# A change to a kernel

A Trainium2 kernel in raw Bass. Each change is traced through the code before it is run; then its result is given, and at the end why.

## The inputs

From the reference program:

~~~python
D_MODEL = 1024
BATCH = 1
SEQ = 512
DEPTH = 1
S5_GROUPS = 16
S5_GROUP_DIM = 16
S5_WIDTH = S5_GROUPS * S5_GROUP_DIM
S5_STATE = 64
S5_DT_MIN = 1e-3
S5_DT_MAX = 1e-1
MLSTM_HEADS = 4
MLSTM_HEAD_DIM = 96
MLSTM_WIDTH = MLSTM_HEADS * MLSTM_HEAD_DIM
MLSTM_CHUNK = 128
CONV_WIDTH = 4
FOX_HEADS = 6
FOX_HEAD_DIM = 64
FOX_WIDTH = FOX_HEADS * FOX_HEAD_DIM
FOX_BLOCK = 128
N_BRANCHES = 3
FFN_HIDDEN = -(-8 * D_MODEL // (3 * 256)) * 256
EPS = 1e-6
IN_SIZES = (S5_WIDTH,
            MLSTM_WIDTH,
            MLSTM_WIDTH,
            MLSTM_WIDTH,
            MLSTM_HEADS,
            MLSTM_HEADS,
            FOX_WIDTH,
            FOX_WIDTH,
            FOX_WIDTH,
            FOX_HEADS,
            N_BRANCHES * D_MODEL)
N_IN = S5_WIDTH + 3 * MLSTM_WIDTH + 2 * MLSTM_HEADS + 3 * FOX_WIDTH + FOX_HEADS + N_BRANCHES * D_MODEL
kernel_name = 'hybrid_s5_mlstm_fox_adaln'
~~~

The reference program's inputs, by name, type and shape:

~~~text
x: float32 [1, 512, 1024]
c: float32 [1, 1024]
mod_w: float32 [1, 1024, 6144]
mod_b: float32 [1, 6144]
norm1_g: float32 [1, 1024]
norm2_g: float32 [1, 1024]
w_in: float32 [1, 1024, 5646]
b_in: float32 [1, 5646]
s5_a_re: float32 [1, 16, 64]
s5_a_im: float32 [1, 16, 64]
s5_log_dt: float32 [1, 16]
s5_b_re: float32 [1, 16, 64, 16]
s5_b_im: float32 [1, 16, 64, 16]
s5_c_re: float32 [1, 16, 16, 64]
s5_c_im: float32 [1, 16, 16, 64]
s5_d: float32 [1, 256]
s5_w_glu: float32 [1, 256, 256]
mlstm_conv_w: float32 [1, 4, 384]
mlstm_conv_b: float32 [1, 384]
mlstm_wq: float32 [1, 4, 96, 96]
mlstm_wk: float32 [1, 4, 96, 96]
mlstm_norm_g: float32 [1, 384]
w_up_s5: float32 [1, 256, 1024]
w_up_mlstm: float32 [1, 384, 1024]
w_up_fox: float32 [1, 384, 1024]
w_out: float32 [1, 1024, 1024]
ffn_w1: float32 [1, 1024, 2816]
ffn_w3: float32 [1, 1024, 2816]
ffn_w2: float32 [1, 2816, 1024]
final_g: float32 [1024]
~~~

## The kernel

This version passes the check below. Parts that the changes do not touch are left out, as marked.

~~~python
import math
from contextlib import ExitStack
import concourse.bass as bass
from concourse import mybir
F32 = mybir.dt.float32
F32R = mybir.dt.float32r
I32 = mybir.dt.int32
ALU = mybir.AluOpType
ACT = mybir.ActivationFunctionType
AX = mybir.AxisListType
P = 128
D = 1024
KB = D // P
L = 512
# ... lines 15 to 20 left out
MH, MD = 4, 96
MW = MH * MD
FH, FD = 6, 64
FW = FH * FD
# ... lines 25 to 33 left out
OFF_MF = OFF_MI + MH
OFF_FQ = OFF_MF + MH
# ... lines 36 to 56 left out
def bcast(ap, n):
    return ap.unsqueeze(2).broadcast_to([ap.shape[0], ap.shape[1], n])
def build(nc, x, c, mod_w, mod_b, norm1_g, norm2_g, w_in, b_in, a_re, a_im, log_dt, b_re, b_im,
# ... lines 60 to 62 left out
    with es:
        base = (nc.sbuf_base + 127) // 128 * 128
        KiB = 1024
        def at(name, shape, dt, kib):
            return nc.alloc_sbuf_tensor_at(name, shape, dt, offset=base + int(kib * KiB))
# ... lines 68 to 77 left out
        ident = sm("ident", [P])
# ... lines 79 to 99 left out
        sel = sm("sel", [10], F32R)
# ... lines 101 to 104 left out
        emt = sm("emt", [NT, MH])
        mden = sm("mden", [2, NT])
        mrms = sm("mrms", [NT * MH])
        nmx = sm("nmx", [2])
# ... lines 109 to 116 left out
        modA = at("modA", [P, 4, 2 * D], F32, 7)
        raw = at("raw", [P, 4, KB, P], F32, 39)
        wlo = at("wlo", [P, 4, KB, P], F32R, 39)
        whi = at("whi", [P, 3, KB, P], F32R, 55)
        gates = at("gates", [P, 24, L], F32, 67)
        whi_3 = at("whi_3", [P, KB, P], F32R, 67)
        tab_c = at("tab_c", [P, NS5, P], F32, 115)
        tab_s = at("tab_s", [P, NS5, P], F32, 71)
        sst = at("sst", [P, 2, NS5, P], F32, 75)
        hkr = at("hkr", [P, NS5, P], F32, 83)
        dall = at("dall", [P, 2, NS5, 5, 32], F32, 87)
        uj = at("uj", [P, 2, 4, P], F32, 97)
        pq = at("pq", [P, 2, L], F32, 97)
        u4 = at("u4", [P, NS5, P], F32, 101)
        rsc = at("rsc", [P, 2, L], F32, 105)
        g4 = at("g4", [P, NS5, P], F32, 107)
        pp = at("pp", [P, 2, L], F32, 111)
        pb = at("pb", [P, 2, L], F32, 111)
        xnT = at("xnT", [P, KB, L], F32, 99)
        hs = at("hs", [P, 2, L], F32, 121)
        xtok = at("xtok", [P, NT, D], F32, 115)
        y5 = at("y5", [P, 2, 4, P], F32, 115)
        cx = at("cx", [P, 3, L], F32, 119)
        khi = at("khi", [P, 3, L], F32R, 119)
        mqk = at("mqk", [P, 3, L], F32, 125)
        hall = at("hall", [P, NT, MW], F32, 125)
        ym_hi = at("ym_hi", [P, 3, L], F32R, 125)
        X = 131
        wqk = at("wqk", [P, 12, MD], F32, X)
        wglu = at("wglu", [P, 2, S5W], F32, X + 11.5)
        pm = at("pm", [P, 1280], F32, X + 6.5)
        vtmp = at("vtmp", [P, 2, L], F32, X + 6.5)
        tmpa = at("tmpa", [P, 2, L], F32, X + 6.5)
        ctmp = at("ctmp", [P, L], F32, X + 11.5)
        tpos = at("tpos", [P, P], F32, X + 11.5)
        bT = at("bT", [P, 2, NS5, P], F32, X + 13.5)
# ... lines 153 to 159 stand in the diff
        msq = at("msq", [P, NT, MW], F32, Z)
        hm = at("hm", [P, 3, L], F32, Z)
        mo = at("mo", [P, 3, L], F32, Z + 6.125)
        vf = at("vf", [P, NT, FW], F32, Z + 12.125)
        qhi = at("qhi", [P, 3, L], F32R, Z + 18.125)
        qf = at("qf", [P, 3, L], F32, Z + 24.125)
        qlo = at("qlo", [P, 3, L], F32R, Z + 24.125)
        kf = at("kf", [P, 3, L], F32, Z + 30.125)
        klo = at("klo", [P, 3, L], F32R, Z + 30.125)
        fz = at("fz", [36, L], F32, Z + 30.125)
        rt = at("rt", [36, L], F32, Z + 32.125)
        lf = at("lf", [10, L], F32, Z + 34.125)
        modB = at("modB", [P, 4, 2 * D], F32, Z)
        fcum = at("fcum", [10, L], F32, Z + 36.125)
        rows1 = at("rows1", [P, P], F32, Z + 36.125)
        rows2 = at("rows2", [P, P], F32, Z + 36.625)
        negm = at("negm", [MH, L], F32, Z + 38.125)
        bsrc = at("bsrc", [P, 2, NS5, GD], F32, Z + 38.125)
        bbar = at("bbar", [P, 2, NS5, GD], F32, Z + 39.125)
        nft = at("nft", [P, 2, L], F32R, Z + 40.125)
        negr = at("negr", [36, L], F32R, Z + 42.125)
        bx = at("bx", [P, 2, NS5, GD], F32, Z + 40.125)
        by = at("by", [P, 2, NS5, GD], F32, Z + 41.125)
        dy = at("dy", [P, 2, NS5, 32], F32, Z + 40.125)
        dx = at("dx", [P, 2, NS5, 32], F32, Z + 44.125)
        cdup = at("cdup", [P, 2, 2, 2, NST], F32, Z + 42.125)
        fo = at("fo", [P, FW], F32, Z + 44.125)
        tmpp = at("tmpp", [P, L], F32, Z + 44.125)
        modrow = at("modrow", [1, 2, 512], F32, Z + 32.125)
        assert Z + 46.125 <= 207.5
        fox = at("fox", [P, 3, L], F32, X + 6)
        ym_lo = at("ym_lo", [P, 3, L], F32R, Z)
        ys_hi = at("ys_hi", [P, 2, L], F32R, X + 13.5)
        ys_lo = at("ys_lo", [P, 2, L], F32R, X + 17.5)
        yf_hi = at("yf_hi", [P, 3, L], F32R, X)
        yf_lo = at("yf_lo", [P, 3, L], F32R, Z + 6)
        slab = at("slab", [P, 4, D], F32, 91)
        macc = [at("macc0", [P, D], F32, X + 21.5), at("macc1", [P, D], F32, X + 25.5),
                at("macc2", [P, D], F32, X + 21.5), at("macc3", [P, D], F32, 107)]
        XT = Z + 12.125
        xtok2 = at("xtok2", [P, NT, D], F32, XT)
        xT = at("xT", [P, KB, L], F32, XT + 16)
        mt = [at("mt0", [P, 3, L], F32, 115), at("mt1", [P, 3, L], F32, X + 6)]
        sq = at("sq", [P, 2, L], F32, 115)
        sqa = at("sqa", [P, L], F32, 121)
        htmp = at("htmp", [P, 4, L], F32, 123)
        htm2 = at("htm2", [P, 4, L], F32, 131)
        whi4 = at("whi4", [P, 4, KB, P], F32R, 55)
        a_hi = at("a_hi", [P, NF, L], F32R, 71)
        a_lo = at("a_lo", [P, NF, L], F32R, 71 + 44)
        sil = at("sil", [P, 2, L], F32, 159)
        aa = at("aa", [P, 2, L], F32, 163)
        sq2 = at("sq2", [P, 2, L], F32, 159)
        sqa2 = at("sqa2", [P, L], F32, 163)
        gfin = at("gfin", [P, D], F32, 167)
        x1g = at("x1g", [P, KB, L], F32, XT)
        otok = at("otok", [P, NT, D], F32, 71)
        assert 171 <= XT
        ps = [es.enter_context(nc.psum_tensor(f"bank{i}", [P, 512], F32)) for i in range(8)]
        s_const = sem("constants_ready")
        s_zero = sem("zeroed_for_dma")
        s_rows = sem("rows2_loaded")
        s_rows1 = sem("rows1_loaded")
        s_ldt = sem("log_dt_repeated")
        s_x = [sem(f"x_loaded{i}") for i in range(NT)]
        s_mod0 = [sem(f"mod_first_loaded{i}") for i in range(KB)]
        s_small = sem("small_weights_loaded")
        s_s5w = sem("s5_weights_loaded")
        w_loaded = [sem(f"w_loaded{i}") for i in range(4)]
        w_hi = sem("w_hi_ready")
        w_lo = sem("w_lo_ready")
        w_mm = sem("w_chunk_multiplied")
        act_step = sem("act_step")
        dve_step = sem("dve_step")
        pool_step = sem("pool_step")
        s_t3 = sem("s5_exponent_ready")
        s_mag = sem("s5_decay_ready")
        t_rows = sem("rows_transposed")
        t_cols = sem("columns_copied")
        s_cf = sem("silu_c_ready")
        s_modd = sem("mod_first_summed_dve")
# ... lines 241 to 288 left out
        s_rows_m = sem("m_rows_in_parts")
# ... lines 290 to 312 left out
        s_nft = sem("fox_forget_rows")
# ... lines 314 to 316 left out
        s_ft = sem("fox_p_transposed")
# ... lines 318 to 321 left out
        s_foc = sem("fox_out_copied")
        s_yhi = sem("branch_hi")
# ... lines 324 to 362 left out
        row = 0
        for v, n in ((norm1_g, 8), (norm2_g, 8), (mod_b, 48), (b_in[0:OFF_MI], 11), (b_in[OFF_FQ:OFF_FF], 9),
                     (b_in[OFF_G:NIN], 24), (None, 12), (conv_b, 3), (norm_g, 3), (s5_d, 2)):
            ROWS1.append((conv_w.rearrange("t (i n) -> (t i) n", n=P) if v is None else row_view(v, n), n, row))
            row += n
        assert row == P
# ... lines 369 to 379 left out
        PE_COLS = ((1280, 1792), (1792, 2048))
# ... lines 381 to 385 left out
        MQK_AT = [18 + 3 * h for h in range(MH)]
# ... lines 387 to 397 left out
        def _(sp_):
# ... lines 399 to 414 left out
            for q, src in enumerate((c_re, c_im)):
# ... lines 416 to 419 left out
            for c0, n, at0 in ((OFF_MF, MH, 0), (OFF_FF, FH, MH), (OFF_MI, MH, 32)):
# ... lines 421 to 424 left out
            for q, src in enumerate((wq, wk)):
                for e, (h, _, p0, p1, d0) in enumerate(HEAD_PARTS):
                    sp_.dma_start(wqk[p0:p1, 6 * q + e, :], src[h, d0:d0 + p1 - p0, :]).then_inc(s_small, 16)
            for s in range(4, NA):
                sp_.wait_ge(w_mm, s - 3)
                if s == S_F:
                    for c0, n, at0 in ((OFF_MF, MH, 0), (OFF_FF, FH, MH), (OFF_MI, MH, 32)):
# ... lines 432 to 473 left out
            sp_.dma_start(gfin[:], final_g.rearrange("(a n) -> a n", a=1).broadcast_to([P, D])).then_inc(s_gf, 16)
# ... lines 475 to 497 left out
        def _(pool):
            steps = [0]
            nc.gpsimd.memset(ident[:], 0.0).then_inc(s_const, 1)
# ... lines 501 to 503 left out
            nc.gpsimd.affine_select(out=ident[:], in_=ident[:], compare_op=ALU.not_equal, fill=1.0, base=0,
# ... lines 505 to 513 left out
            def link(ins):
                steps[0] += 1
                ins.then_inc(pool_step, 1)
                pool.wait_ge(pool_step, steps[0])
# ... lines 518 to 527 left out
            def decay():
# ... lines 529 to 531 left out
                ts(c_(PK), c_(PK), MAGIC, None, ALU.subtract)
# ... lines 533 to 552 left out
            for h in range(MH):
# ... lines 554 to 567 left out
            for k in H2_POOL:
                pool.wait_ge(s_hf, k + 1)
                T(h_lo[:, k], htm2[:, k % 4], h_hi[:, k].bitcast(F32), ALU.subtract).then_inc(s_hlop, 1)
# ... lines 571 to 579 left out
        def _(act):
            steps = [0]
            def link(ins):
                steps[0] += 1
                ins.then_inc(act_step, 1)
                act.wait_ge(act_step, steps[0])
# ... lines 586 to 589 left out
            act.dma_start(rows2[104:112, :].rearrange("i (j n) -> i j n", n=32),
                          s5_d.rearrange("(i n) -> i n", n=32).unsqueeze(1).broadcast_to([NS5, 4, 32])
# ... lines 592 to 602 left out
            A(rstd[:], ssq[:], ACT.Sqrt, bias=epst[:, 0:1], scale=1.0 / D).then_inc(s_std, 1)
# ... lines 604 to 606 left out
            def tables():
# ... lines 608 to 610 left out
                A(tab_c[:], tab_c[:], ACT.Sin, bias=halfpi[:, 0:1], scale=-TURN).then_inc(s_tab, 1)
# ... lines 612 to 620 left out
            def evac(s):
# ... lines 622 to 624 left out
                if kind == "f":
                    act.wait_ge(s_small, 16 * 15)
                    A(fz[:], src[0:36, :], ACT.Identity, bias=fbias[0:36, 0:1]).then_inc(s_evac, 1)
# ... lines 628 to 630 left out
                if kind == "u":
                    A(uj[:, i], src[:].rearrange("p (c j) -> p j c", j=4), ACT.Identity, bias=b).then_inc(s_evac, 1)
                elif kind in ("mqk", "fk"):
                    dst = {"mqk": mqk, "fk": kf}[kind]
                    A(dst[:, i], src[:], ACT.Identity, bias=b).then_inc(s_evac, 1)
                elif kind in ("mv", "fv"):
# ... lines 637 to 639 left out
                    A(vtmp[:, v % 2], src[:], ACT.Identity, bias=b).then_inc(s_evac, 1)
                elif kind == "mo":
                    act.wait_ge(s_halfb, 4)
                    A(mo[:, i], src[:], ACT.Tanh, bias=hb[:, 24 + i:25 + i], scale=0.5).then_inc(s_evac, 1)
                elif kind == "fq":
                    A(qf[:, i], src[:], ACT.Identity, bias=bq8[:, i:i + 1], scale=FD ** -0.5).then_inc(s_evac, 1)
                    act.wait_ge(s_evac, s + 1)
                    A(qhi[:, i], qf[:, i], ACT.Copy).then_inc(s_qhi, 1)
                else:
                    if i == 0:
                        act.wait_ge(s_ymm, 2)
                    if i == 12:
                        act.wait_ge(s_slabd, 4 * KB)
                    if i == 20:
                        act.wait_ge(s_mcol, 4)
                    if i == 22:
                        act.wait_ge(s_y5, 2)
                    A(gates[:, i], src[:], ACT.Tanh, bias=hb[:, i:i + 1], scale=0.5).then_inc(s_evac, 1)
            def v_copy(v):
                act.wait_ge(s_vt, v + 1)
                src = ps[6][:].rearrange("p (t n) -> p t n", n=P)
                if v >= 3:
                    A(vf[:, :, (v - 3) * P:(v - 2) * P], src, ACT.Copy).then_inc(s_vc, 1)
                    return
                if v == 0:
                    act.wait_ge(s_mod1, 2)
                cuts = sorted({v * P, (v + 1) * P} | {m for m in range(0, MW, MD) if v * P < m < (v + 1) * P})
                for c0, c1 in zip(cuts, cuts[1:]):
                    h, d0 = divmod(c0, MD)
                    ins = A(vm[:, :, h, d0:d0 + c1 - c0], src[:, :, c0 - v * P:c1 - v * P], ACT.Copy)
                ins.then_inc(s_vc, 1)
            def fox_k_hi(i):
                act.wait_ge(s_mqk, MH)
                act.wait_ge(s_evac, A_CHUNKS.index(("fk", i)) + 1)
                A(khi[:, i], kf[:, i], ACT.Copy).then_inc(s_khi, 1)
            def fox_copy(n):
                t, h = divmod(n, FH)
                act.wait_ge(s_ft, n + 1)
                if n >= 2:
                    act.wait_ge(s_fv, n - 1)
                A(pt[:, n % 2, 0:P * (t + 1)], ps[5][:, 0:P * (t + 1)], ACT.Copy).then_inc(s_fc, 1)
# ... lines 681 to 692 stand in the diff
                A(yf_hi[:, :, t * P:(t + 1) * P], fox[:, :, t * P:(t + 1) * P], ACT.Copy).then_inc(s_yhi, 1)
            def row_copy(n):
                act.wait_ge(s_mrow, n + 1)
                ln = PE_COLS[n][1] - PE_COLS[n][0]
                A(modrow[:, n, 0:ln], ps[4 + n][0:1, 0:ln], ACT.Copy).then_inc(s_mrowc, 1)
            for k in range(KB):
                act.wait_ge(s_xt, k + 1)
                A(xnT[:, k], ps[k % 4][:], ACT.Copy).then_inc(s_xnc, 1)
            row_copy(0)
            row_copy(1)
            hi(0)
            hi(1)
            for k in range(KB):
                act.wait_ge(s_modc, 2 + 2 * (k // 4))
                b, g = modc[:, k:k + 1], gs1[:, k:k + 1]
                if k % 2:
                    if k >= 3:
                        act.wait_ge(s_hlo, k - 1)
                    A(hs[:, 1], xnT[:, k], ACT.Identity, bias=b, scale=g).then_inc(s_hs, 1)
                A(h_hi[:, k], xnT[:, k], ACT.Identity, bias=b, scale=g).then_inc(s_hhi, 1)
            hi(2)
            hi(3)
            for t in range(1, S_F1):
                if t >= 4:
                    hi(t)
                if 3 <= t < NA + 3:
                    evac(t - 3)
                if 11 <= t < 17:
                    v_copy(t - 11)
                if t == 7:
                    tables()
                if t == B_AT + 3:
                    act.wait_ge(s_bt, 4)
                    for g in range(4):
                        q, ut = divmod(g, 2)
                        A(bT[:, q, 4 * ut:4 * ut + 4, :].rearrange("p a b -> p (a b)"), ps[BT_BANK[g]][:],
                          ACT.Copy).then_inc(s_btc, 1)
                    blocks = bpad[:].rearrange("n q i j g p -> n (q i) j (g p)")
                    A(blocks[:, :, 0:3], blocks[:, :, 3:4].broadcast_to([P, 16, 3, 32]), ACT.Copy).then_inc(s_brep, 1)
# ... lines 732 to 740 left out
                if t == 16:
                    link(A(lf[:], fz[0:10, :], ACT.Abs))
                    link(A(lf[:], lf[:], ACT.Exp, scale=-1.0))
                    A(lf[:], lf[:], ACT.Ln, bias=1.0).then_inc(s_ln, 1)
                if t == 20:
                    act.wait_ge(s_gt, 1)
                    A(emt[:], gt[:, :, 32:36], ACT.Exp).then_inc(s_emt, 1)
# ... lines 748 to 758 left out
                for h in range(MH):
# ... lines 760 to 768 left out
                    if t == a + 5:
                        for j in range(NT):
                            w = pm[:, PJ[j]:PJ[j] + L - P * j]
                            act.wait_ge(s_md, NT * h + j + 1)
                            A(w, w, ACT.Exp).then_inc(s_me, 1)
# ... lines 774 to 778 left out
                if t == 36:
                    act.wait_ge(s_mvar, 1)
                    A(mrms[:], mrms[:], ACT.Sqrt, bias=epst[:, 0:1], scale=1.0 / MD).then_inc(s_mstd, 1)
                if t == 38:
                    act.wait_ge(s_y5, 2)
                    act.wait_ge(s_ms, NT * MH)
# ... lines 785 to 813 left out
                if 0 <= n < KB:
                    for m in ([n - 1] if n else []) + ([n] if n == KB - 1 else []):
                        act.wait_ge(s_sum, 2 * (m + 1))
                        A(m_hi[:, m], mt[m % 2][:, 0], ACT.Copy, scale=0.5).then_inc(s_mhi, 1)
# ... lines 818 to 841 left out
            A(rstd[:], ps[5][:, 0:NT], ACT.Sqrt, bias=epst[:, 0:1], scale=1.0 / D).then_inc(s_std, 1)
            act.wait_ge(w_loaded[(S_F1 + 2) % 4], SLOT_LOADS[S_F1 + 2])
            A(whi4[:, (S_F1 + 2) % 4], raw[:, (S_F1 + 2) % 4], ACT.Copy).then_inc(w_hi, 1)
            for k in range(KB):
                b = modc[:, 24 + k:25 + k]
                act.wait_ge(s_h2, k + 1)
                if k in H2_POOL:
                    A(htm2[:, k % 4], htmp[:, k % 4], ACT.Identity, bias=b)
                A(h_hi[:, k], htmp[:, k % 4], ACT.Identity, bias=b).then_inc(s_hf, 1)
# ... lines 851 to 896 left out
            A(rstd[:], ps[6][:, 8:8 + NT], ACT.Sqrt, bias=epst[:, 0:1], scale=1.0 / D).then_inc(s_std, 1)
# ... lines 898 to 902 left out
        def _(dve):
            V = nc.vector
            steps = [0]
            def link(ins):
                steps[0] += 1
                ins.then_inc(dve_step, 1)
                dve.wait_ge(dve_step, steps[0])
# ... lines 910 to 925 left out
            def vectors():
# ... lines 927 to 930 left out
                V.tensor_scalar(bq8[:], vec[:, fq0:fq0 + 3], FD ** -0.5, None, ALU.mult).then_inc(s_halfb, 1)
# ... lines 932 to 945 left out
            def exact_exp(o, src):
# ... lines 947 to 949 left out
                ts(c_(KQ), c_(KQ), MAGIC, None, ALU.subtract)
# ... lines 951 to 964 left out
            ts(c_(KQ), c_(KQ), MAGIC, None, ALU.subtract)
# ... lines 966 to 978 left out
            def angles(i):
                r = tab_c[:, i]
                ts(r, tpos[:], sp[:, THP, i:i + 1], MAGIC, ALU.mult, ALU.add)
                ts(r, r, MAGIC, None, ALU.subtract)
                stt(r, tpos[:], f_hi[:, i:i + 1], r, ALU.mult, ALU.subtract)
                stt(r, tpos[:], sp[:, TLO, i:i + 1], r, ALU.mult, ALU.add)
                V.tensor_scalar(r, r, -0.5, 0.5, ALU.max, ALU.min).then_inc(s_ang, 1)
            def coefficients():
# ... lines 987 to 1003 left out
                tt(c_(CI), c_(T1), c_(T2), ALU.subtract)
# ... lines 1005 to 1016 left out
            def b_block(j):
# ... lines 1018 to 1022 left out
                V.tensor_tensor(bpad[:, :, :, j].rearrange("n q i g p -> n (q i) g p"),
                                bbar[:].rearrange("n q i p -> n (q i) p").unsqueeze(2).broadcast_to([P, 16, 2, GD]),
                                bmask[:, 0].rearrange("n (g p) -> n g p", p=GD).unsqueeze(1).broadcast_to([P, 16, 2, GD]),
                                ALU.mult).then_inc(s_bpad, 1)
            def c_masked():
                dve.wait_ge(s_ct, 1)
                dve.wait_ge(s_bpad, 4)
                for q in range(2):
                    V.tensor_tensor(dall[:, q, :, 0, :], ps[5][:, 256 * q:256 * q + 256].rearrange("n (i p) -> n i p", p=32),
                                    bmask[:, q].unsqueeze(1).broadcast_to([P, NS5, 32]), ALU.mult).then_inc(s_ctc, 1)
# ... lines 1033 to 1056 left out
            def lo(s):
                dve.wait_ge(w_hi, s + 1)
                if s == S_F:
                    V.tensor_tensor(wlo[:, s % 4, :, 0:10], raw[:, s % 4, :, 0:10],
                                    w_high(s)[:, :, 0:10].bitcast(F32), ALU.subtract)
                    V.tensor_tensor(wlo[:, s % 4, :, 32:36], raw[:, s % 4, :, 32:36],
                                    w_high(s)[:, :, 32:36].bitcast(F32), ALU.subtract).then_inc(w_lo, 1)
                else:
                    V.tensor_tensor(wlo[:, s % 4], raw[:, s % 4], w_high(s).bitcast(F32),
                                    ALU.subtract).then_inc(w_lo, 1)
# ... lines 1067 to 1081 left out
            for k in range(KB):
# ... lines 1083 to 1094 left out
                V.tensor_tensor(h_lo[:, k], hs[:, k % 2], h_hi[:, k].bitcast(F32), ALU.subtract).then_inc(s_hlo, 1)
            lo(2)
            lo(3)
            def s5_rotate(ut):
# ... lines 1099 to 1110 left out
                V.tensor_tensor(pp[:, 1], pp[:, 1], pq[:, 1], ALU.subtract).then_inc(s_rot, 1)
            def s5_scan(ut):
                dve.wait_ge(s_rot, ut + 1)
                for i in range(4):
                    decay = sp[:, M4, 4 * ut + i:4 * ut + i + 1].broadcast_to([P, P])
# ... lines 1116 to 1118 left out
                ins.then_inc(s_scan, 1)
            def s5_back(ut):
                dve.wait_ge(s_scan, ut + 1)
                co = tab_c[:, 4 * ut:4 * ut + 4].rearrange("p i c -> p (i c)")
                si = tab_s[:, 4 * ut:4 * ut + 4].rearrange("p i c -> p (i c)")
                V.tensor_tensor(pp[:, 0], co, rsc[:, 0], ALU.mult)
                V.tensor_tensor(pq[:, 0], si, rsc[:, 1], ALU.mult)
                V.tensor_tensor(pp[:, 1], si, rsc[:, 0], ALU.mult)
                link(V.tensor_tensor(pq[:, 1], co, rsc[:, 1], ALU.mult))
                for q in range(2):
                    a, b = (w[:, q].rearrange("p (i c) -> p i c", c=P)[:, :, 0:P - 1] for w in (pp, pq))
                    ins = V.tensor_tensor(sst[:, q, 4 * ut:4 * ut + 4, 1:P], a, b, ALU.add if q else ALU.subtract)
                ins.then_inc(s_state, 1)
            def d_diagonal(ut):
                dve.wait_ge(s_kc, ut + 1)
                for i in range(4 * ut, 4 * ut + 4):
                    ins = V.scalar_tensor_tensor(out=hkr[:, i], in0=ident[:], scalar=s5c[:, 104 + i:105 + i],
                                                 in1=hkr[:, i], op0=ALU.mult, op1=ALU.add)
                ins.then_inc(s_hd, 1)
            def forget_rows():
                link(V.memset(rt[:], 0.0))
                dve.wait_ge(s_ln, 1)
                link(V.scalar_tensor_tensor(out=lf[:], in0=fz[0:10, :], scalar=0.0, in1=lf[:],
                                            op0=ALU.min, op1=ALU.subtract))
                link(V.tensor_tensor_scan(fcum[:], ones[0:10, 0:1].broadcast_to([10, L]), lf[:], 0.0,
                                          ALU.mult, ALU.add))
                link(V.tensor_copy(rt[0:MH, :], fz[32:36, :]))
                link(V.tensor_tensor(rt[0:MH, :], rt[0:MH, :], fcum[0:MH, :], ALU.subtract))
                link(V.tensor_tensor_scan(negm[:], rt[0:MH, :], rt[0:MH, :], 0.0, ALU.max, ALU.max))
                link(V.tensor_tensor(rt[32:36, :], negm[:], fcum[0:MH, :], ALU.add))
                link(V.tensor_scalar(rt[32:36, :], rt[32:36, :], -1.0, None, ALU.mult))
                V.tensor_scalar(negm[:], negm[:], -1.0, None, ALU.mult).then_inc(s_rt, 1)
            def m_rows():
                dve.wait_ge(s_rt, 1)
                link(V.tensor_scalar(negr[:], ones[0:36, 0:1].broadcast_to([36, L]), 0.0, None, ALU.mult))
                link(V.tensor_copy(negr[0:MH, :], negm[:]))
# ... lines 1155 to 1161 stand in the diff
                    return vec[:, V_CW + 3 * tap + i:V_CW + 3 * tap + i + 1]
                link(V.tensor_scalar(cx[:, i], mqk[:, i], wc(3), vec[:, V_CB + i:V_CB + i + 1],
                                     ALU.mult, ALU.add))
                for back in range(1, 4):
                    ins = V.scalar_tensor_tensor(out=cx[:, i, back:L], in0=mqk[:, i, 0:L - back],
                                                 scalar=wc(3 - back), in1=cx[:, i, back:L],
                                                 op0=ALU.mult, op1=ALU.add)
                    if back < 3:
                        link(ins)
                    else:
                        ins.then_inc(s_conv, 1)
            m_bank = {0: (3, 0), 1: (4, 0), 3: (4, 384), 2: (7, 0)}
            def m_args(h):
                dve.wait_ge(s_ms, NT * h + 1)
                if h:
                    dve.wait_ge(s_mnum, h)
                for j in range(NT):
                    V.tensor_scalar(pm[:, PJ[j]:PJ[j] + L - P * j], ps[6][:, P * j:L], gt[:, j, h:h + 1], 0.0,
                                    ALU.add, ALU.min).then_inc(s_md, 1)
            def m_weight(h):
                for j in range(NT):
                    dve.wait_ge(s_ms, NT * h + j + 1)
                    dve.wait_ge(s_me, NT * h + j + 1)
                    b, c0 = m_bank[j]
                    w = pm[:, PJ[j]:PJ[j] + L - P * j]
                    V.tensor_tensor(w, w, ps[b][:, c0:c0 + L - P * j], ALU.mult).then_inc(s_mp, 1)
            def m_head(h):
                dve.wait_ge(s_mnum, h + 1)
                if h == 0:
                    dve.wait_ge(s_emt, 1)
                num = ps[5][:, 0:NT * (MD + 1)].rearrange("p (t n) -> p t n", n=MD + 1)
                den = num[:, :, MD]
                link(V.scalar_tensor_tensor(out=mden[:, 0], in0=den, scalar=-1.0, in1=emt[:, :, h],
                                            op0=ALU.mult, op1=ALU.max))
                link(V.tensor_tensor(mden[:, 0], den, mden[:, 0], ALU.max))
                link(V.reciprocal(mden[:, 1], mden[:, 0]))
                V.tensor_tensor(hall[:, :, MD * h:MD * h + MD], num[:, :, 0:MD], bcast(mden[:, 1], MD),
                                ALU.mult).then_inc(s_mh, 1)
            hall16 = hall[:].rearrange("p t (h n) -> p (t h) n", n=MD)
            def m_variance():
                dve.wait_ge(s_mh, MH)
                link(V.tensor_tensor(msq[:], hall[:], hall[:], ALU.mult))
                V.tensor_reduce(mrms[:], msq[:].rearrange("p t (h n) -> p (t h) n", n=MD), AX.X,
                                ALU.add).then_inc(s_mvar, 1)
            def m_norm():
                dve.wait_ge(s_mstd, 1)
                link(V.reciprocal(mrms[:], mrms[:]))
                V.tensor_tensor(hall16, hall16, bcast(mrms[:], MD), ALU.mult).then_inc(s_mn, 1)
            def m_out(i):
                dve.wait_ge(s_mt, i + 1)
                V.scalar_tensor_tensor(out=hm[:, i], in0=mo[:, i], scalar=1.0, in1=ps[(2, 7, 2)[i]][:],
                                       op0=ALU.add, op1=ALU.mult).then_inc(s_hm, 1)
            def nft_row(t):
                if t >= 2:
                    dve.wait_ge(s_fs, FH * (t - 1))
                ln = P * (t + 1)
                if t == 0:
                    dve.wait_ge(s_ms, NT * MH)
                    link(V.tensor_scalar(nft[:], ones[:, 0:2].unsqueeze(2).broadcast_to([P, 2, L]), 0.0, None,
                                         ALU.mult))
# ... lines 1222 to 1230 stand in the diff
            def fox_k_lo(i):
                dve.wait_ge(s_khi, i + 1)
                V.tensor_tensor(klo[:, i], kf[:, i], khi[:, i].bitcast(F32), ALU.subtract).then_inc(s_klo, 1)
            def fox_max(n):
                t, h = divmod(n, FH)
                b = ps[3 + n % 2]
                dve.wait_ge(s_fs, n + 1)
                if n >= 2:
                    dve.wait_ge(s_fe, n - 1)
                link(V.tensor_tensor(b[:, P * t:P * t + P], b[:, P * t:P * t + P], negmask[:], ALU.add))
                V.tensor_reduce(nmx[:, n % 2:n % 2 + 1], b[:, 0:P * (t + 1)], AX.X, ALU.max,
                                negate=True).then_inc(s_fm, 1)
            def fox_out(t):
                dve.wait_ge(s_fe, FH * (t + 1))
                link(V.reciprocal(rinv[:, FH * t:FH * t + FH], rsum[:, FH * t:FH * t + FH]))
                dve.wait_ge(s_fv, FH * (t + 1))
                if t:
                    dve.wait_ge(s_fot, t)
                else:
                    dve.wait_ge(s_nft, NT)
                V.tensor_tensor(fo[:].rearrange("p (h n) -> p h n", n=FD),
                                ps[6][:, 0:FW].rearrange("p (h n) -> p h n", n=FD),
                                bcast(rinv[:, FH * t:FH * t + FH], FD), ALU.mult).then_inc(s_fo, 1)
            def fox_out_copy(t):
                dve.wait_ge(s_fot, t + 1)
                V.tensor_copy(fox[:, :, t * P:(t + 1) * P],
                              ps[5][:, 0:FW].rearrange("p (i n) -> p i n", n=P)).then_inc(s_foc, 1)
            def fox_lo(t):
                dve.wait_ge(s_yhi, 5 + t + 1)
                sl = slice(t * P, (t + 1) * P)
                V.tensor_tensor(yf_lo[:, :, sl], fox[:, :, sl], yf_hi[:, :, sl].bitcast(F32),
                                ALU.subtract).then_inc(s_ylo, 1)
            def merge_lo(n):
                dve.wait_ge(s_mhi, n + 1)
                V.scalar_tensor_tensor(out=m_lo[:, n], in0=mt[n % 2][:, 0], scalar=0.5,
                                       in1=m_hi[:, n].bitcast(F32), op0=ALU.mult,
                                       op1=ALU.subtract).then_inc(s_mlo, 1)
            def gated(n):
# ... lines 1269 to 1272 left out
                m0, banks = mt[n % 2], ((0, 1, 2), (3, 4, 7))[n % 2]
# ... lines 1274 to 1306 left out
            for t in range(1, S_F1):
# ... lines 1308 to 1365 left out
                for h in range(MH):
# ... lines 1367 to 1382 left out
                if t == 38:
                    for i in range(2):
                        dve.wait_ge(s_yhi, i + 1)
                        V.scalar_tensor_tensor(out=ys_lo[:, i].rearrange("p (c j) -> p j c", j=4), in0=y5[:, i],
                                               scalar=0.5,
                                               in1=ys_hi[:, i].bitcast(F32).rearrange("p (c j) -> p j c", j=4),
                                               op0=ALU.mult, op1=ALU.subtract).then_inc(s_ylo, 1)
# ... lines 1390 to 1394 left out
                if t == 42:
                    for i in range(3):
                        dve.wait_ge(s_yhi, 2 + i + 1)
                        V.scalar_tensor_tensor(out=ym_lo[:, i], in0=hm[:, i], scalar=ngh[:, i:i + 1],
                                               in1=ym_hi[:, i].bitcast(F32), op0=ALU.mult,
                                               op1=ALU.subtract).then_inc(s_ylo, 1)
# ... lines 1401 to 1436 left out
            def lo4(s):
                dve.wait_ge(w_hi, s + 1)
                V.tensor_tensor(wlo[:, s % 4], raw[:, s % 4], whi4[:, s % 4].bitcast(F32),
                                ALU.subtract).then_inc(w_lo, 1)
# ... lines 1441 to 1446 left out
            def h2_lo(k):
                dve.wait_ge(s_hf, k + 1)
                V.scalar_tensor_tensor(out=h_lo[:, k], in0=htmp[:, k % 4], scalar=modc[:, 24 + k:25 + k],
                                       in1=h_hi[:, k].bitcast(F32), op0=ALU.add, op1=ALU.subtract
# ... lines 1451 to 1466 left out
            def act_product(n, u, dst):
# ... lines 1468 to 1472 left out
                V.tensor_tensor(dst(a_lo), aa[:, u], dst(a_hi).bitcast(F32), ALU.subtract).then_inc(s_alo, 1)
            with dve.Fori(0, NF // 2 - 1) as i:
                for u in range(2):
                    n = i * 2 + u
                    act_product(n, u, lambda a: a[:, bass.ds(n, 1), :].rearrange("p a b -> p (a b)"))
                    for w in range(2):
                        s = S_F1 + 4 + 2 * u + w
                        dve.wait_ge(w_hi, i * 4 + (s + 1))
                        V.tensor_tensor(wlo[:, s % 4], raw[:, s % 4], whi4[:, s % 4].bitcast(F32),
                                        ALU.subtract).then_inc(w_lo, 1)
            def lo_w2(q):
# ... lines 1484 to 1486 left out
                V.tensor_tensor(wlo[:, s % 4, 0:nk], raw[:, s % 4, 0:nk], whi4[:, s % 4, 0:nk].bitcast(F32),
                                ALU.subtract).then_inc(w_lo, 1)
# ... lines 1489 to 1514 left out
        def _(pe):
            mm = nc.tensor.matmul
            tr = nc.tensor.transpose
            def split_mm(dst, w_h, w_l, m_h, m_l, first, last):
                mm(dst, w_h, m_l, start=first, stop=False)
                mm(dst, w_h, m_h, start=False, stop=False)
                return mm(dst, w_l, m_h, start=False, stop=last)
# ... lines 1522 to 1524 left out
            tr(ps[4][:, 0:P], rows2[:], ident[:]).then_inc(t_rows, 1)
            def turn_vectors():
                pe.wait_ge(s_rows1, 16 * len(ROWS1))
                tr(ps[6][:, 0:P], rows1[:], ident[:]).then_inc(t_rows, 1)
            def mod_rows(k):
# ... lines 1530 to 1532 left out
                for n, (c0, c1) in enumerate(PE_COLS):
                    ins = mm(ps[4 + n][0:1, 0:c1 - c0], cf[:, k:k + 1], (modA, modB)[k // 4][:, k % 4, c0:c1],
# ... lines 1535 to 1537 left out
            def x_transposes(k):
# ... lines 1539 to 1541 left out
                for t in range(NT):
                    ins = tr(ps[k % 4][:, t * P:(t + 1) * P], xtok[:, t, k * P:(k + 1) * P], ident[:])
                ins.then_inc(s_xt, 1)
            def keep_clock(n, bank=6):
                for _ in range(n):
                    mm(ps[bank][:, 0:2 * P], ident[:], ones[:].unsqueeze(1).broadcast_to([P, 2, P]),
                       start=True, stop=True)
            def mod_columns(bank, cols):
                for i in cols:
                    mm(ps[bank][:, i:i + 1], macc1st[:, i * P:(i + 1) * P], ones[:, 0:1], start=True, stop=True)
            def mod_row_columns(bank, n, cols):
                for i in cols:
                    c0 = i * P - PE_COLS[n][0]
                    ins = mm(ps[bank][:, i:i + 1], modrow[:, n, c0:c0 + P], ones[0:1, 0:1], start=True, stop=True)
                return ins
            def b_transposes(g):
                q, ut = divmod(g, 2)
                pe.wait_ge(s_bpad, 4)
                for j in range(4):
                    ins = tr(ps[BT_BANK[g]][:, j * P:(j + 1) * P],
                             bpad[:, q, 4 * ut + j].rearrange("n j g p -> n (j g p)"), ident[:])
# ... lines 1563 to 1584 left out
            def c_transposes():
                pe.wait_ge(s_s5w, 16 * 6)
                for q in range(2):
                    for ut in range(2):
                        c0 = (2 * q + ut) * P
                        ins = tr(ps[5][:, c0:c0 + P], cdup[:, q, ut].rearrange("p a b -> p (a b)"), ident[:])
                ins.then_inc(s_ct, 1)
            def s5_in(ut):
# ... lines 1593 to 1595 left out
                for i in range(4 * ut, 4 * ut + 4):
                    for q in range(2):
                        ins = mm(ps[VIN_BANK[ut][q]][:, (i % 4) * P:(i % 4 + 1) * P], bT[:, q, i, :], u4[:, i],
                                 start=True, stop=True)
                ins.then_inc(s_vin, 1)
            def s5_lags(ut):
# ... lines 1602 to 1605 left out
                for i in range(4 * ut, 4 * ut + 4):
                    for q in range(2):
                        ins = mm(ps[5][:, (i % 4) * P:(i % 4 + 1) * P],
# ... lines 1609 to 1611 left out
            def s5_y(ut):
# ... lines 1613 to 1616 left out
                for i in range(4 * ut, 4 * ut + 4):
                    dst = ps[Y5_BANK[ut]][:, (i % 4) * P:(i % 4 + 1) * P]
                    for q in range(2):
                        mm(dst, dall[:, q, i, 1:5, :].rearrange("n k p -> n (k p)"), sst[:, q, i],
                           start=(q == 0), stop=False)
                    ins = mm(dst, hkr[:, i], u4[:, i], start=False, stop=True)
                ins.then_inc(s_ymm, 1)
            def v_transposes(v):
# ... lines 1625 to 1627 left out
                for t in range(NT):
                    ins = tr(ps[6][:, t * P:(t + 1) * P], vtmp[:, v % 2, t * P:(t + 1) * P], ident[:])
                ins.then_inc(s_vt, 1)
            def m_qk(h):
# ... lines 1632 to 1642 left out
                parts = [(e, part[1]) for e, part in enumerate(HEAD_PARTS) if part[0] == h]
                for q, bank in enumerate((2, 5)):
                    for n, (e, tile) in enumerate(parts):
                        ins = mm(ps[bank][0:MD, :], wqk[:, 6 * q + e, :], cx[:, tile], start=(n == 0),
                                 stop=(n == len(parts) - 1))
                ins.then_inc(s_mqk, 1)
            def m_scores(h):
                if h:
                    pe.wait_ge(s_md, NT * h)
                else:
# ... lines 1653 to 1656 left out
                    pe.wait_ge(s_rows_m, 1)
                mm(ps[6][:], sel[0:36, h:h + 1].broadcast_to([36, P]), negr[:], start=True, stop=True)
# ... lines 1659 to 1661 left out
                for j in range(NT):
                    b, c0 = {0: (3, 0), 1: (4, 0), 3: (4, 384), 2: (7, 0)}[j]
                    mm(ps[b][:, c0:c0 + L - P * j], kr[:, h % 2, j * P:(j + 1) * P], qr[:, h % 2, j * P:L],
                       start=True, stop=True).then_inc(s_ms, 1)
            def m_numerators(h):
                pe.wait_ge(s_mk, NT * (h + 1))
                pe.wait_ge(s_pad, 2)
                if h < MH - 1:
                    pe.wait_ge(s_mqkc, 2 * (h + 2))
                for t in range(NT):
                    for j in range(t + 1):
                        c0 = PJ[j] + P * (t - j)
                        ins = mm(ps[5][:, t * (MD + 1):(t + 1) * (MD + 1)], pm[:, c0:c0 + P], vm[:, j, h, :],
                                 start=(j == 0), stop=(j == t))
                ins.then_inc(s_mnum, 1)
            def glu(n):
                pe.wait_ge(s_wglu, 16)
                pe.wait_ge(s_y5l, 16 * 16)
                if n == 0:
                    pe.wait_ge(s_mqkc, 2 * MH)
                    pe.wait_ge(s_late, 2)
                else:
                    pe.wait_ge(s_mp, NT * MH)
                for k in range(2):
                    ins = mm(ps[(2, 7)[n]][:], wglu[:, k, n * P:(n + 1) * P],
                             y5[:, k].rearrange("p j c -> p (j c)"), start=(k == 0),
                             stop=(k == 1))
                ins.then_inc(s_glu, 1)
            def m_transposes(i):
                pe.wait_ge(s_mn, 1)
                pe.wait_ge(s_glut, 2)
                if i == 2:
                    pe.wait_ge(s_hm, 1)
                for t in range(NT):
                    ins = tr(ps[(2, 7, 2)[i]][:, t * P:(t + 1) * P], hall[:, t, i * P:(i + 1) * P], ident[:])
                ins.then_inc(s_mt, 1)
            def fox_score_pair(pair):
                t, i = divmod(pair, FH // 2)
                ln = P * (t + 1)
                pe.wait_ge(s_nft, t + 1)
                if pair:
                    pe.wait_ge(s_fe, 2 * pair)
                else:
                    pe.wait_ge(s_mp, NT * MH)
                    pe.wait_ge(s_qlo, 3)
                if t == 0:
# ... lines 1708 to 1716 stand in the diff
                        mm(b, q[own, i, tok], k[own, i, 0:ln], start=False, stop=False)
                for b, own in heads:
                    mm(b, qhi[own, i, tok], klo[own, i, 0:ln], start=False, stop=True).then_inc(s_fs, 1)
            def fox_transposes(n, outs):
                t, h = divmod(n, FH)
                pe.wait_ge(s_fe, n + 1)
                if n:
                    pe.wait_ge(s_fc, n)
                else:
                    pe.wait_ge(s_mh, MH)
# ... lines 1727 to 1733 stand in the diff
                pe.wait_ge(s_fc, n + 1)
                if h == 0:
                    pe.wait_ge(*((s_fo, t) if t else (s_late, 3)))
                for j in range(t + 1):
                    ins = mm(ps[6][:, FD * h:FD * h + FD], pt[:, n % 2, j * P:(j + 1) * P],
                             vf[:, j, FD * h:FD * h + FD], start=(j == 0), stop=(j == t))
                ins.then_inc(s_fv, 1)
            def fox_out_transposes(t, copied):
                pe.wait_ge(s_fo, t + 1)
                pe.wait_ge(s_fc, copied)
                if t == 3:
                    pe.wait_ge(s_foc, 3)
                for i in range(3):
                    ins = tr(ps[5][:, i * P:(i + 1) * P], fo[:, i * P:(i + 1) * P], ident[:])
                ins.then_inc(s_fot, 1)
            def mid_jobs(t):
                p = t - FOX_AT
                if 0 <= p - 3 < 12:
                    fox_pv(2 * (p - 3))
                if 0 <= p - 2 < 12:
                    fox_transposes(2 * (p - 2), max(0, (t - 36) // 3))
            def late_mod(g):
                pe.wait_ge(s_slabd, KB * (g + 1))
                pe.wait_ge(*((s_mqkc, 2 * 3), (s_mqkc, 2 * 4), (s_md, NT * MH), (s_hm, 2))[g])
                for i in range(KB):
                    ins = mm(ps[LATE_BANK[g]][:, i:i + 1], macc[g][:, i * P:(i + 1) * P], ones[:, 0:1],
                             start=True, stop=True)
                ins.then_inc(s_mcol, 1)
            def jobs(t):
                if t == C_AT:
                    c_transposes()
                if t == B_AT:
                    pe.wait_ge(s_modc, 3)
                    for g in range(4):
                        b_transposes(g)
                if t == 17:
                    pe.wait_ge(s_rt, 1)
                    pe.wait_ge(s_vc, 6)
                    for i in range(NT):
                        ins = tr(ps[6][:, i * 36:(i + 1) * 36], rt[:, i * P:(i + 1) * P], ident[0:36, 0:36])
# ... lines 1774 to 1783 left out
                for h in range(MH):
# ... lines 1785 to 1833 left out
            def x_again(n):
# ... lines 1835 to 1839 left out
                for t in range(NT):
                    ins = tr(ps[6][:, t * P:(t + 1) * P], xtok2[:, t, n * P:(n + 1) * P], ident[:])
                ins.then_inc(s_x2t, 1)
            for n in range(KB):
# ... lines 1844 to 1855 left out
                for b, (y_h, y_l, nk, need) in enumerate(((ys_hi, ys_lo, 2, 2), (ym_hi, ym_lo, 3, 5),
                                                          (yf_hi, yf_lo, 3, 9))):
# ... lines 1858 to 1866 left out
            def square_columns(src, first):
                for t in range(NT):
                    ins = mm(ps[5][:, t:t + 1], src[:, t * P:(t + 1) * P], ones[:, 0:1],
# ... lines 1870 to 1893 left out
            for t in range(NT):
                ins = mm(ps[3][:, t * P:(t + 1) * P], rstd[:, t:t + 1].broadcast_to([P, P]), ident[:],
# ... lines 1896 to 1943 left out
            for g in range(2 * NT):
# ... lines 1945 to 1947 left out
                if g == NT:
                    pe.wait_ge(s_sqa, 2 * (KB - 2))
                    pe.wait_ge(s_sq, 2 * KB)
                    for t_ in range(NT):
                        cols = slice(t_ * P, (t_ + 1) * P)
                        mm(ps[6][:, 8 + t_:9 + t_], sqa2[:, cols], ones[:, 0:1], start=True, stop=False)
                        ins = mm(ps[6][:, 8 + t_:9 + t_], sq2[:, (KB - 1) % 2, cols], ones[:, 0:1],
# ... lines 1955 to 1959 left out
                for i in range(4):
                    ins = tr(ps[FBANK[g]][:, i * P:(i + 1) * P], xT[:, 4 * half + i, t * P:(t + 1) * P], ident[:])
# ... lines 1962 to 1982 left out
~~~

## The check

Each version is built for the chip and then run in the instruction-level simulator with its race detector on. The run must end, and the outputs must be finite and agree with the reference within bounds. A version can fail by a data race, a semaphore race, a deadlock, NaN or inf, wrong values, a read of memory that it has not written, or a refusal by the build. The simulator fills memory that was never written with NaN and refuses most reads of bytes that still belong to an earlier tile.

## Change 1, to the kernel above

~~~diff
--- before.py
+++ after.py
@@ -153,7 +153,7 @@
         qr = at("qr", [MD, 2, L], F32, X + 13.5)
         kr = at("kr", [MD, 2, L], F32, X + 17.5)
         bpad = at("bpad", [P, 2, NS5, 4, 2, GD], F32, X + 21.5)
-        pf = at("pf", [P, 2, L], F32, X + 21.5)
+        pf = at("pf", [P, 3, L], F32, X)
         pt = at("pt", [P, 2, L], F32, X + 25.5)
         Z = X + 29.5
         vm = at("vm", [P, NT, MH, MD + 1], F32, Z)
@@ -681,12 +681,12 @@
             def fox_exp(n):
                 t, h = divmod(n, FH)
                 act.wait_ge(s_fm, n + 1)
-                if n >= 2:
-                    act.wait_ge(s_ft, n - 1)
+                if n >= 3:
+                    act.wait_ge(s_ft, n - 2)
                 if n == 0:
                     act.wait_ge(s_mcol, 3)
                 ln = P * (t + 1)
-                A(pf[:, n % 2, 0:ln], ps[3 + n % 2][:, 0:ln], ACT.Exp, bias=nmx[:, n % 2:n % 2 + 1],
+                A(pf[:, n % 3, 0:ln], ps[3 + n % 2][:, 0:ln], ACT.Exp, bias=nmx[:, n % 2:n % 2 + 1],
                   accum_out=rsum[:, n:n + 1]).then_inc(s_fe, 1)
             def fox_hi(t):
                 act.wait_ge(s_foc, t + 1)
@@ -1155,7 +1155,9 @@
                 link(V.tensor_tensor(negr[32:36, :], negm[:], negr[0:MH, :].bitcast(F32), ALU.subtract))
                 link(V.tensor_scalar(sel[:], ones[:, 0:1].broadcast_to([P, 10]), 0.0, None, ALU.mult))
                 link(V.tensor_copy(sel[0:10, :], ident[0:10, 0:10]))
-                V.tensor_copy(sel[32:42, :], ident[32:42, 32:42]).then_inc(s_rows_m, 1)
+                for r in (32, 64):
+                    link(V.tensor_copy(sel[r:r + 10, :], ident[r:r + 10, r:r + 10]))
+                V.tensor_copy(sel[96:106, :], ident[96:106, 96:106]).then_inc(s_rows_m, 1)
             def conv(i):
                 dve.wait_ge(s_evac, A_CHUNKS.index(("mqk", i)) + 1)
                 def wc(tap):
@@ -1222,9 +1224,12 @@
                 else:
                     dve.wait_ge(s_nft, t)
                 v, n_hi = tmpp[0:10, 0:ln], nft[0:10, t % 2, 0:ln]
+                row = nft[:, t % 2, 0:ln]
                 link(V.tensor_scalar(v, fcum[:, 0:ln], fcum[:, P * t:P * t + 1], -1.0, ALU.subtract, ALU.mult))
                 link(V.tensor_copy(n_hi, v))
-                V.tensor_tensor(nft[32:42, t % 2, 0:ln], v, n_hi.bitcast(F32), ALU.subtract).then_inc(s_nft, 1)
+                V.tensor_copy(row[64:74], v)
+                V.tensor_tensor(row[32:42], v, n_hi.bitcast(F32), ALU.subtract)
+                V.tensor_tensor(row[96:106], v, n_hi.bitcast(F32), ALU.subtract).then_inc(s_nft, 1)
             def fox_q_lo(i):
                 dve.wait_ge(s_qhi, i + 1)
                 V.tensor_tensor(qlo[:, i], qf[:, i], qhi[:, i].bitcast(F32), ALU.subtract).then_inc(s_qlo, 1)
@@ -1708,9 +1713,9 @@
                     pe.wait_ge(s_klo, i + 1)
                 tok = slice(t * P, (t + 1) * P)
                 heads = [(ps[3 + e][:, 0:ln], slice(FD * e, FD * e + FD)) for e in range(2)]
-                for e, (b, _) in enumerate(heads):
+                for e, (b, own) in enumerate(heads):
                     h = 2 * i + e
-                    mm(b, sel[:, MH + h:MH + h + 1].broadcast_to([P, P]), nft[:, t % 2, 0:ln],
+                    mm(b, sel[own, MH + h:MH + h + 1].broadcast_to([FD, P]), nft[own, t % 2, 0:ln],
                        start=True, stop=False)
                 for q, k in ((qlo, khi), (qhi, khi)):
                     for b, own in heads:
@@ -1727,7 +1732,7 @@
                 if outs:
                     pe.wait_ge(s_foc, outs)
                 for j in range(t + 1):
-                    ins = tr(ps[5][:, j * P:(j + 1) * P], pf[:, n % 2, j * P:(j + 1) * P], ident[:])
+                    ins = tr(ps[5][:, j * P:(j + 1) * P], pf[:, n % 3, j * P:(j + 1) * P], ident[:])
                 ins.then_inc(s_ft, 1)
             def fox_pv(n):
                 t, h = divmod(n, FH)
~~~

### Trace

1. The diff, in order.
 - `pf` goes from [P,2,L] at `X + 21.5` to [P,3,L] at `X`, with X = 131.
 - `fox_exp` takes slot `n % 3` and waits `s_ft >= n - 2` from n = 3.
 - `m_rows` adds identity blocks to `sel` at partitions 64:74 and 96:106. `s_rows_m` moves to the last copy.
 - `nft_row` adds writes of `nft` at partitions 64:74 and 96:106. `s_nft` moves to the last write.
 - `fox_score_pair` makes its first matmul with K = 64 on `own`, into banks 3 and 4.
 - `fox_transposes` reads slot `n % 3`.

2. Slot arithmetic. exp(3) reuses slot 0, last read by the transposes of n = 0, whose increment brings `s_ft` to 1. The wait is `n - 2` = 1. exp(10) reuses slot 1 from n = 7 and waits for 8. exp(23) reuses slot 2 from n = 20 and waits for 21. Each value is exactly the completion needed, and reader and writer both use `n % 3`.

3. Does the looser wait expose another buffer? `nmx[:, n % 2]` is written by `fox_max(n)` after `s_fe >= n - 1`, so exp(n-2) has read it. Banks 3 and 4 are rewritten by pair p only after `s_fe >= 2 * pair`. `pt[:, n % 2]` keeps `s_fv >= n - 1`. `rsum` has its own column per n. None of these rested on the old `s_ft` wait, and a smaller threshold cannot add a deadlock.

4. `sel`. `c = MH + h` runs from 4 to 9. Rows 0:64 hold ones at partitions c and 32 + c. Rows 64:128 hold ones at 64 + c and 96 + c, since `ident[r:r+10, r:r+10]` is a 10 by 10 identity. The remaining partitions are zeroed by the linked `V.tensor_scalar(sel[:], ...)`, which names all partitions. The copies for 32 and 64 are linked and the last increments `s_rows_m`. `m_scores` waits for that and reads `sel[0:36, ...]`, whose content is unchanged. The first fox matmul is later in the PE program. All four blocks are therefore ready.

5. `nft`. For t = 0 every partition of both slots is zeroed under a link, after `s_ms >= NT * MH`, which also covers the overlap with `negr`. For each t, `n_hi` is rounded into 0:10 and linked. `row[64:74]` receives the same `v` through the same F32R output type, so it equals the high part. `row[32:42]` and `row[96:106]` receive `v - n_hi`. `row` is a two-dimensional slice with `ln` columns, so `row[64:74]` has shape [10, ln], matching `v`. Both inputs of each subtraction start at partition 0, so the two-quadrant hang condition of the Trainium skill's VectorE page does not arise.

6. Three writes, one increment: is `s_nft` enough? The instructions are on VectorE. The Trainium skill's PSUM page calls that queue strict FIFO, and the increment is attached to the last engine instruction. That page speaks of queue order, while the VectorE page says a following op does not start until the pipeline empties unless it is not held. Here outputs start at partitions 64, 32 and 96, so each start quadrant differs from the last output's. Under that page's `held` rule each later write waits for the earlier ones to finish. The increment therefore covers all three. The next `nft_row` waits `s_nft >= t` before changing `tmpp`, so the three late readers of `v` are finished as well.

7. Reuse of `nft` slots: t = 2 waits `s_fs >= 6` and t = 3 waits for 12. Those are all the scores of blocks 0 and 1, and each block's first matmuls precede its `s_fs` increments in the in-order matmul stream.

8. Score matmul legality and value. The stationary operand is [64, 128] and the moving operand [64, ln], both starting at partition 0 or both at 64. For e = 0 every matmul to bank 3 uses rows 0:64, and for e = 1 every matmul to bank 4 uses rows 64:128. Two row tiles never share a bank. `start=True` stands on the first matmul of each group and covers all 128 output partitions. For h = 1 the sum is nft[64 + 5] + nft[96 + 5], high plus low, the same bias as before.

9. Memory of the moved `pf`. It takes 3 * 512 * 4 = 6144 bytes, so 131 to 137 KiB. `pm` begins at 137.5 and `fox` at `X + 6` = 137. Both are clear. `wqk` takes 12 * 96 * 4 = 4608 bytes from 131. Its last reader is `m_qk(3)`. fox_exp(0) follows `s_fm`, which follows `s_fs`, which PE raises only after `s_mp >= NT * MH`, reachable only once head 3 is scored. So `wqk` is dead by then. `mqk` and `hall` end at 131. `htm2` at 131 belongs to the second half.

10. One more tensor lies there: `yf_hi = at("yf_hi", [P, 3, L], F32R, X)`. It has the same start and size, so `yf_hi[:, s, col]` is byte for byte `pf[:, s, col]`. `fox_hi(t)` writes `yf_hi[:, :, t * P:(t + 1) * P]` after `s_foc >= t + 1` only. Before the change this range was free once `wqk` was dead, so any moment was safe. Is it safe now?

11. By hand for block 0. `s_foc` = 1 requires the PV products of n = 0..5 and their output transposes. Blocks 1 to 3, n = 6..23, still need `pf[:, n % 3, 0:ln]` with ln of at least 256, which contains columns 0:128 of all three slots. If `fox_hi(0)` is issued before exp(23), a later exp overwrites the branch's high half. Also, `s_foc` = 1 says nothing of the PE transposes of n = 6, 7 and later reading those bytes, so the ACT write and the PE read would be unordered. `fox_hi(3)` is safe, since `s_foc` = 4 follows all of block 3.

12. When are `fox_hi(0..2)` issued? The calls are in the omitted ACT loop, so this cannot be settled from print. What shows: the output copies are spread over the loop, since `max(0, (t - 36) // 3)` demands one by step 39 and two by step 42. `fox_hi` and `fox_lo` are split per token block with per-block waits `s_foc, t + 1` and `5 + t + 1`, a form that serves interleaving. The `s_yhi` numbering puts them after the three ym parts, whose low halves are at step 42, which can still precede the last exps. No printed wait holds `fox_hi(0)` behind `s_ft` = 24. A placement of all four at the end would save the version.

13. Weighing. The slots, `sel`, `nft` and the row-tiled bias all close. The riskiest new access is the `pf` write and read at X against `yf_hi`, and no printed line closes it. If the calls are interleaved as their form suggests, the first thing met should be an ACT write of `yf_hi` against an unordered PE read of `pf`, with wrong fox outputs behind it. The forecast is a data race, held with moderate confidence because the call sites are unseen.

Verdict before the run: it fails with a data race (chance of passing: 42 in 100).

### Result

The version failed with a data race.

~~~text
RaceCondition: Single-core race (core 0)
READ(pf_125) without proper synchronization with prior op WRITE(yf_hi_161) which is Activation instruction #250, but this READ is only synchronized with Activation instructions through #249.
Prior Instruction I-1352 : ACT Activation wait:S[fox_out_copied]>=1 out=[dt.float32r@yf_hi_161_set:[[1536, 128], [512, 3], [1, 128]]] in=[dt.float32@fox_157_set:[[1536, 128], [512, 3], [1, 128]], 0, 1, 0] func=ActivationFunctionType.Copy  update:S[branch_hi]++1
Current Instruction I-5001 :  PE Matmult wait:S[fox_out_copied]>=2 out=[dt.float32@bank5_set:[[512, 128], [1, 128]]] in=[dt.float32@ident_49_set:[[128, 128], [1, 128]], dt.float32@pf_125_set+1024:[[1536, 128], [1, 128]]] start_tensor_calc=True stop_tensor_calc=True is_transpose=True tile_size=(128, 128) tile_position=(0, 0) 
~~~

## Trying a fix

Step 11 found it: Activation #250, waiting fox_out_copied >= 1, is fox_hi(0) writing yf_hi_161. The PE transpose, waiting for 2, reads pf_125+1024, slot 2, over those bytes. Live slots need other space: X + 21.5, X + 23.5 and dead negm's 2 KiB at Z + 38.125.

~~~diff
--- before.py
+++ after.py
@@ -154,7 +154,8 @@
         kr = at("kr", [MD, 2, L], F32, X + 17.5)
         bpad = at("bpad", [P, 2, NS5, 4, 2, GD], F32, X + 21.5)
-        pf = at("pf", [P, 3, L], F32, X)
         pt = at("pt", [P, 2, L], F32, X + 25.5)
         Z = X + 29.5
+        pf = [at("pf0", [P, L], F32, X + 21.5), at("pf1", [P, L], F32, X + 23.5),
+              at("pf2", [P, L], F32, Z + 38.125)]
         vm = at("vm", [P, NT, MH, MD + 1], F32, Z)
         msq = at("msq", [P, NT, MW], F32, Z)
@@ -687,5 +688,5 @@
                     act.wait_ge(s_mcol, 3)
                 ln = P * (t + 1)
-                A(pf[:, n % 3, 0:ln], ps[3 + n % 2][:, 0:ln], ACT.Exp, bias=nmx[:, n % 2:n % 2 + 1],
+                A(pf[n % 3][:, 0:ln], ps[3 + n % 2][:, 0:ln], ACT.Exp, bias=nmx[:, n % 2:n % 2 + 1],
                   accum_out=rsum[:, n:n + 1]).then_inc(s_fe, 1)
             def fox_hi(t):
@@ -1733,5 +1734,5 @@
                     pe.wait_ge(s_foc, outs)
                 for j in range(t + 1):
-                    ins = tr(ps[5][:, j * P:(j + 1) * P], pf[:, n % 3, j * P:(j + 1) * P], ident[:])
+                    ins = tr(ps[5][:, j * P:(j + 1) * P], pf[n % 3][:, j * P:(j + 1) * P], ident[:])
                 ins.then_inc(s_ft, 1)
             def fox_pv(n):
~~~

No slot meets yf_hi now. Slots 0 and 1 keep the old range and its s_mcol guard. Slot 2 ends at Z + 40.125, where nft starts, and fcum ends where it begins; negm's last read precedes s_rows_m. Later xT[:, 5] takes these bytes, likely behind x_again on PE. The risks are that unseen order and a fault the race hid; both look small. Chance of passing: 88 in 100.

The patched version passed the check.

The patched version passed; it was not run on a chip. The patch cures the fault: `yf_hi` no longer shares bytes with a `pf` slot, and no wait was added. Three slots and the looser `s_ft` wait stay; only the single tensor at `X` is given up. The forecast names `negm` alone for slot 2, but `bsrc` and `bbar` lie there too. Its order for `xT[:, 5]` was a guess at left-out lines.

## Why change 1 failed

Two tensors may share bytes only when every conflicting pair of their uses is ordered and no value still to be read is overwritten. Change 1 put `pf` on the bytes of `yf_hi`, while `fox_hi(0)` waits only for `s_foc >= 1`. The message names that write and a PE read of slot 2 as unordered. Before the change `pf` lay at `X + 21.5`, so `yf_hi` could be written block by block while later blocks still used `pf`. A chip would be harmed: `fox_hi(0)` can overwrite probabilities before PE reads them (not run).

The trace in hindsight. The forecast was right. Steps 10 and 11 decided it. Step 12 rested on left-out call sites and guessed that `fox_hi` is interleaved; the message bears that out for `fox_hi(0)`.

Step 11 is too strong in saying that `s_foc` = 1 "says nothing of the PE transposes of n = 6, 7". `s_foc` follows `s_fot`, and the output transposes first wait `pe.wait_ge(s_fc, copied)`, so transposes numbered below `copied` are covered. That argument's value is not printed. Later transposes stay uncovered, as the reported one does.

Step 10 speaks of one more tensor on these bytes, but `a_lo` starts at 115 and reaches over them too. It belongs to the feed-forward half and is not in the reported race.

The patched version passed with `pf` off the bytes of `yf_hi` and `fox_hi` unchanged, which bears out the shared bytes as the cause.

To carry over. When a buffer is moved to a new address or enlarged, list every other name on those bytes. Check that, on the bytes they share, the last use of each earlier name comes before the first write of the moved buffer, and that the moved buffer's last use comes before the first write of each later name. A per-block write that starts while other blocks are still running needs separate bytes or an order behind the last use of the bytes it writes.
